# A change to a kernel

A Trainium2 kernel in raw Bass. Each change is traced through the code before it is run; then its result is given, and at the end why.

## The inputs

From the reference program:

~~~python
D_MODEL = 1024
BATCH = 1
SEQ = 512
DEPTH = 1
HEAD_DIM = 64
N_HEADS_SB = 8
N_HEADS_FOX = 8
D_SB = N_HEADS_SB * HEAD_DIM
D_FOX = N_HEADS_FOX * HEAD_DIM
D_MIX = D_SB + D_FOX
D_IN = 3 * D_SB + 3 * D_FOX + N_HEADS_FOX
D_FF = 2816
D_PLE = 256
BLOCK_Q = 128
EPS = 1e-6
FFN_RES_WEIGHT = 0.5
FORGET_BIAS_INIT = 3.0
kernel_name = "hybrid_stickbreak_fox_macaron_block"
_drawn_inputs = setup_inputs
def setup_inputs(seed: int = 0) -> dict:
    key = jax.random.key(seed)
    ks = iter(jax.random.split(key, 32))
    def dense(shape, fan_in):
        return jax.random.normal(next(ks), (DEPTH,) + shape, jnp.float32) * (fan_in ** -0.5)
    def gain(dim):
        return 1.0 + 0.02 * jax.random.normal(next(ks), (DEPTH, dim), jnp.float32)
    inp = {}
    inp["x"] = jax.random.normal(next(ks), (BATCH, SEQ, D_MODEL), jnp.float32)
    inp["p"] = jax.random.normal(next(ks), (DEPTH, BATCH, SEQ, D_PLE), jnp.float32)
    inp["ffn1_pre_g"] = gain(D_MODEL)
    inp["ffn1_w_gate"] = dense((D_MODEL, D_FF), D_MODEL)
    inp["ffn1_w_up"] = dense((D_MODEL, D_FF), D_MODEL)
    inp["ffn1_w_down"] = dense((D_FF, D_MODEL), D_FF)
    inp["ffn1_post_g"] = gain(D_MODEL)
    inp["mix_pre_g"] = gain(D_MODEL)
    inp["w_in"] = dense((D_MODEL, D_IN), D_MODEL)
    inp["b_forget"] = FORGET_BIAS_INIT + 0.5 * jax.random.normal(next(ks), (DEPTH, N_HEADS_FOX), jnp.float32)
    inp["sb_group_g"] = gain(D_SB)
    inp["fox_group_g"] = gain(D_FOX)
    inp["w_out"] = dense((D_MIX, D_MODEL), D_MIX)
    inp["mix_post_g"] = gain(D_MODEL)
    inp["ffn2_pre_g"] = gain(D_MODEL)
    inp["ffn2_w_gate"] = dense((D_MODEL, D_FF), D_MODEL)
    inp["ffn2_w_up"] = dense((D_MODEL, D_FF), D_MODEL)
    inp["ffn2_w_down"] = dense((D_FF, D_MODEL), D_FF)
    inp["ffn2_post_g"] = gain(D_MODEL)
    inp["ple_pre_g"] = gain(D_MODEL)
    inp["w_ple_gate"] = dense((D_MODEL, D_MODEL), D_MODEL)
    inp["w_ple_proj"] = dense((D_PLE, D_MODEL), D_PLE)
    inp["ple_post_g"] = gain(D_MODEL)
    return inp
def setup_inputs(seed=0):
    import zlib
    import numpy as np
    out = dict(_drawn_inputs(seed))
    spreads = {}
    factors = {'ffn1_pre_g': 3.938,
     'ffn1_post_g': 5.565,
     'mix_pre_g': 3.333,
     'sb_group_g': 23.919,
     'fox_group_g': 24.442,
     'mix_post_g': 12.32,
     'ffn2_pre_g': 24.019,
     'ffn2_post_g': 37.685,
     'ple_pre_g': 33.9,
     'ple_post_g': 24.111}
    for name, (base, spread) in spreads.items():
        noise = np.random.default_rng([zlib.crc32(name.encode()), seed]).standard_normal(out[name].shape)
        drawn = base * np.exp(spread * noise) if base else spread * noise
        out[name] = __import__('jax').numpy.asarray(drawn.astype(out[name].dtype))
    for name, factor in factors.items():
        out[name] = (out[name] * factor).astype(out[name].dtype)
    return out
~~~

## The kernel

This version passes the check below. Parts that the changes do not touch are left out, as marked.

~~~python
import concourse.bass as bass
from concourse import mybir
from contextlib import ExitStack
P = 128
SEQ = 512
D = 1024
DC = D // P
FF = 2816
FC = FF // P
HEADS = 8
HD = 64
TILES = HEADS // 2
D_PLE = 256
TB = SEQ // P
EPS = 1e-6
MASKED = -1e30
GAINS = [("ffn1_pre_g", 8), ("ffn1_post_g", 8), ("mix_pre_g", 8), ("sb_group_g", 4), ("fox_group_g", 4),
# ... lines 18 to 26 left out
UP_UNITS = STEPS * STEP_UNITS
DOWN_UNITS = 2 * FC
# ... lines 29 to 38 left out
U_UP = [0, UP_UNITS + DOWN_UNITS + TILES * TILE_UNITS + OUT_UNITS]
U_DOWN = [u + UP_UNITS for u in U_UP]
U_MIX = U_DOWN[0] + DOWN_UNITS
U_OUT = U_MIX + TILES * TILE_UNITS
U_PAIR = U_OUT + PARTS
UNITS = U_DOWN[1] + DOWN_UNITS
# ... lines 45 to 58 left out
def build(nc, t, out):
    f32, f32r = mybir.dt.float32, mybir.dt.float32r
    ALU, ACT, AX = mybir.AluOpType, mybir.ActivationFunctionType, mybir.AxisListType.X
    MUL, ADD, SUB, MAX, MIN = ALU.mult, ALU.add, ALU.subtract, ALU.max, ALU.min
    def ds(start, size):
        return bass.ds(start, size)
    with ExitStack() as ctx:
        def sb(name, shape, dt=f32):
            return ctx.enter_context(nc.sbuf_tensor(name, shape, dt))
        def sem(name):
            return ctx.enter_context(nc.semaphore(name))
        def plain(ap):
            return ap.bitcast(f32)
        xT = sb("xT", [P, DC, SEQ])
        xg = sb("xg", [P, 2, DC, SEQ], f32r)
        big = sb("big", [P, 2 * FC, SEQ], f32r)
        w_raw = sb("w_raw", [P, SLOTS, 4 * P])
        w_r = sb("w_r", [P, 2, SLOTS, 4 * P], f32r)
        scratch = sb("scratch", [P, 6912])
        acc = sb("acc", [P, 2, SEQ])
        sq = sb("sq", [P, 2, SEQ])
        rms = sb("rms", [P, 2, SEQ])
        gains = sb("gains", [P, GAIN_ROWS])
        ident = sb("ident", [P, P])
        ones = sb("ones", [P, P])
        const_r = sb("const_r", [P, 5, P], f32r)
        f4 = sb("f4", [P, SEQ], f32r)
        pick = sb("pick", [P, 2, HEADS])
        b_col = sb("b_col", [HEADS, 1])
        eps_col = sb("eps_col", [P, 1])
        stat = sb("stat", [P, 4, TB])
# ... lines 90 to 99 stand in the diff
        pt_r = [wide[:, 2 + i, :] for i in range(2)]
        w_ple = [big[:, 0:PLE_UNITS, :], big[:, FC:FC + PLE_UNITS, :]]
        pT_r = [xg[:, i, DC - 2:DC, :] for i in range(2)]
        gu = [scratch[:, i * SEQ:(i + 1) * SEQ] for i in range(4)]
        y_low = scratch[:, 2048:4096].rearrange("p (c n) -> p c n", n=SEQ)
        ple_raw = gu[0:2]
        sig = gu
        g_post = scratch[:, 2048:3072]
        p_in = scratch[:, 5120:6144].rearrange("p (b n) -> p b n", n=D_PLE)
        pT = [scratch[:, 4096 + i * SEQ:4096 + (i + 1) * SEQ] for i in range(2)]
        e_tok = [w_raw[:, i, :] for i in range(TB)] + [scratch[:, 4096 + i * SEQ:4096 + (i + 1) * SEQ] for i in range(TB)]
        y_sb = scratch[:, 2560:6656].rearrange("p (c n) -> p c n", n=SEQ)
        x_in = scratch[:, 2560:6656].rearrange("p (b n) -> p b n", n=D)
        hold = scratch[:, 0:3072].rearrange("p (c n) -> p c n", n=SEQ)
        el = scratch[:, 3072:4352]
        spf = scratch[:, 4352:5632]
        pr = scratch[:, 5632:6912]
        wf_raw = scratch[:, 6656:6720].rearrange("p (k n) -> p k n", n=HEADS)
        gains_in = scratch[0:GAIN_ROWS, 1536:1536 + P]
        const_in = scratch[:, 0:5 * P].rearrange("p (i n) -> p i n", n=P)
        scan_ones = el[0:HEADS, 0:SEQ]
        fz, fa, fl = (spf[0:HEADS, 0:SEQ], spf[0:HEADS, SEQ:2 * SEQ], pr[0:HEADS, 0:SEQ])
        bank = [ctx.enter_context(nc.psum_tensor(f"bank{i}", [P, SEQ], f32)) for i in range(8)]
        Z, O_BANK, G_BANK, L_BANKS, T_BANK = bank[0:3], bank[3], bank[4], [bank[5], bank[6]], bank[7]
        gains_loaded, b_loaded, wf_loaded, p_loaded = map(sem, ("gains_loaded", "b_loaded", "wf_loaded", "p_loaded"))
        first_gains_loaded = sem("first_gains_loaded")
        x_loaded = [sem(f"x_loaded{i}") for i in range(2)]
        raw_loaded = [sem(f"raw_loaded{i}") for i in range(SLOTS)]
        raw_loaded_2nd = [sem(f"raw_loaded_2nd{i}") for i in range(SLOTS)]
        w_hi, w_lo, w_used = sem("w_hi"), sem("w_lo"), sem("w_used")
        zeroed, consts, const_hi = sem("zeroed"), sem("consts"), sem("const_hi")
        gains_t, gains_ready, x_t = sem("gains_t"), sem("gains_ready"), sem("x_t")
        x_ready, xg_hi, xg_lo = sem("x_ready"), sem("xg_hi"), sem("xg_lo")
        squared, acc_zero, added, summed, ln_done, rms_ready = map(sem, (
            "squared", "acc_zero", "added", "summed", "ln_done", "rms_ready"))
# ... lines 135 to 140 stand in the diff
            "hold_ready", "qk_hi", "qk_lo", "v_t", "v_hi", "v_lo"))
        z_done, absz, exp_z, lnz, sp_full, sp_hi, sp_lo, tri_done, a_exp, a_hi, a_lo = map(sem, (
            "z_done", "absz", "exp_z", "lnz", "sp_full", "sp_hi", "sp_lo", "tri_done", "a_exp", "a_hi", "a_lo"))
        aug_ready, l_done, neg_max, p_exp, rcp, p_scaled, pt_done, pt_hi, pt_lo = map(sem, (
            "aug_ready", "l_done", "neg_max", "p_exp", "rcp", "p_scaled", "pt_done", "pt_hi", "pt_lo"))
        o_done, o_hi, o_out = sem("o_done"), sem("o_hi"), sem("o_out")
        part_hi, part_lo = sem("part_hi"), sem("part_lo")
        fox_done, y_half, y_out = sem("fox_done"), sem("y_half"), sem("y_out")
        p_t, p_copied, p_hi, p_lo = sem("p_t"), sem("p_copied"), sem("p_hi"), sem("p_lo")
        ple_loaded = [sem(f"ple_loaded{i}") for i in range(2)]
        ple_hi, ple_lo, g_post_loaded = sem("ple_hi"), sem("ple_lo"), sem("g_post_loaded")
        e_done, e_copied, gate_done, sig_done, e_out, e_squared, eg_out = map(sem, (
            "e_done", "e_copied", "gate_done", "sig_done", "e_out", "e_squared", "eg_out"))
        pre_ln, pre_ready, post_sum, post_ln, post_ready = map(sem, (
            "pre_ln", "pre_ready", "post_sum", "post_ln", "post_ready"))
        xt_done, out_ready = sem("xt_done"), sem("out_ready")
        out_stored = [sem(f"out_stored{i}") for i in range(4)]
        block = ctx.enter_context(nc.Block())
        @block.sync
        def _(sp):
            def load_gains(names, loaded):
                for name, rows in names:
                    sp.dma_start(gains_in[GAIN_AT[name]:GAIN_AT[name] + rows, :],
# ... lines 164 to 166 left out
            def load_x(half):
                c = slice(512 * half, 512 * half + 512)
# ... lines 169 to 171 left out
            def load_unit(u, slot, src, k, size=4 * P):
                if not isinstance(u, int) or u >= SLOTS:
                    sp.wait_ge(w_lo, u - SLOTS + 1)
                dst = w_raw[:, slot, 0:size].rearrange("p (k n) -> p k n", k=k)
                sp.dma_start(dst, src).then_inc(raw_loaded[slot], 16)
            def load_up(f):
                w = [t[f"ffn{f + 1}_w_{kind}"][0].rearrange("(k p) n -> p k n", p=P) for kind in ("gate", "up")]
                def step_unit(s, j):
                    q, kind = divmod(j, 2)
                    load_unit(U_UP[f] + STEP_UNITS * s + j, j % SLOTS,
                              w[kind][:, 2 * q:2 * q + 2, ds(s * 256, 256)], 2)
# ... lines 183 to 206 left out
            def load_down(f):
                w = t[f"ffn{f + 1}_w_down"][0].rearrange("(k p) n -> p k n", p=P)
                def step(s):
                    for j in range(4):
                        half, c = divmod(j, 2)
                        load_unit(U_DOWN[f] + 4 * s + j, j,
# ... lines 213 to 228 left out
                for j in range(TAIL_UNITS):
# ... lines 230 to 232 left out
                    u = U_DOWN[f] + 4 * BODY_STEPS + j
# ... lines 234 to 239 left out
            for j, (kp, cp) in enumerate(MIX_FIRST):
                u = U_MIX + j
                sp.wait_ge(w_lo, u - SLOTS + 1)
                c0, c1 = MIX_PAIRS[cp]
                for k, loaded in enumerate((raw_loaded, raw_loaded_2nd)):
                    sp.dma_start(w_raw[:, u % SLOTS, 256 * k:256 * k + 256].rearrange("p (c n) -> p c n", c=2),
                                 w_six[:, 2 * kp + k, c0:c1 + 1:c1 - c0, 0:P]).then_inc(loaded[u % SLOTS], 16)
            with sp.Fori(1, TILES) as tile:
                for j in range(TILE_UNITS):
                    c, kh = divmod(j, 2)
                    load_unit(U_MIX + TILE_UNITS * tile + j, j % SLOTS,
# ... lines 251 to 254 left out
            for i in range(DC // 2):
                u = U_PAIR + PAIR_UNITS * i
                c = slice(2 * P * i, 2 * P * (i + 1))
# ... lines 258 to 274 left out
        def _(pool):
# ... lines 276 to 288 left out
            pool.memset(plain(f4[:, :]), 0.0).then_inc(consts, 1)
# ... lines 290 to 292 left out
                                          pattern=[[-sign, m.shape[-1]]], channel_multiplier=sign)
            select(ident[:, :], 1, ALU.not_equal, 1.0).then_inc(consts, 1)
            select(const_in[:, 0, :], 1, ALU.not_equal, 1.0).then_inc(consts, 1)
            select(const_in[:, 1, :], 1, ALU.is_ge, 0.0).then_inc(consts, 1)
            select(const_in[:, 3, :], -1, ALU.is_gt, MASKED).then_inc(consts, 1)
            select(const_in[:, 4, :], 1, ALU.is_ge, MASKED).then_inc(consts, 1)
            for i in range(4):
                if i % 2:
                    pool.wait_ge(consts, 9 + i)
                select(pick[:, i // 2, :], 1, ALU.not_equal, 1.0, base=-32 * i).then_inc(consts, 1)
            def add_squares(n, chunks=DC):
                if n:
                    pool.wait_ge(summed, n)
                pool.memset(acc[:, 0, :], 0.0).then_inc(acc_zero, 1)
                pool.wait_ge(acc_zero, n + 1)
                for k in range(chunks):
                    at = 8 * n + k
                    pool.wait_ge(squared, at + 1)
                    if at:
# ... lines 312 to 318 stand in the diff
            add_squares(N_MIX_POST, DC - 2)
            add_squares(N_FFN2_PRE)
            add_squares(N_PLE_PRE)
        CONSTS = 13
        def w_slot(p, slot, first, size=P):
            return w_r[:, p, slot, first:first + size]
        @block.scalar
        def _(act):
            def split_hi(u, slot, after=None):
                if after is not None:
                    act.wait_ge(w_used, after)
                if isinstance(u, int):
                    act.wait_ge(raw_loaded[slot], 16 * (u // SLOTS + 1))
                    if U_MIX <= u < U_MIX + TILE_UNITS:
                        act.wait_ge(raw_loaded_2nd[slot], 16 * ((u - U_MIX) // SLOTS + 1))
                else:
                    act.wait_ge(raw_loaded[slot], u)
                act.activation(w_slot(0, slot, 0, 4 * P), w_raw[:, slot, :], ACT.Copy).then_inc(w_hi, 1)
            def ahead(base, i, stride, j):
# ... lines 338 to 344 left out
            def squares(at, src, rows=slice(0, P), par=0):
                if not isinstance(at, int) or at >= 2:
                    act.wait_ge(added, at - 1)
                act.activation(sq[rows, par, :], src, ACT.Square).then_inc(squared, 1)
# ... lines 349 to 353 left out
            def prep(stage, n, gain, used, between=None):
                g = GAIN_AT[gain]
                if used:
                    act.wait_ge(w_used, used)
                for k in range(DC):
                    act.wait_ge(x_ready, DC * stage + k + 1)
                    act.activation(xg[:, 0, k, :], xT[:, k, :], ACT.Copy, scale=gains[:, g + k:g + k + 1]).then_inc(xg_hi, 1)
# ... lines 361 to 363 left out
            def up(f, pre_bank):
                n = N_FFN1_PRE if f == 0 else N_FFN2_PRE
                def step(s, first=False, p_copy=False):
                    for j in range(EARLY if first else 0, STEP_UNITS):
                        ahead(U_UP[f], s, STEP_UNITS, j)
                        if p_copy and j == 5:
                            for c in range(2):
                                act.wait_ge(p_t, c + 1)
                                act.activation(pT[c], bank[6 + c][:, :], ACT.Copy).then_inc(p_copied, 1)
# ... lines 373 to 378 left out
                    for a in range(2):
                        at = 2 * s + (2 * STEPS * f + a + 1)
                        act.wait_ge(h_f, at)
                        act.activation(H[0][:, ds(2 * s + a, 1), :], gu[2 + a].unsqueeze(1), ACT.Copy).then_inc(h_hi_s, 1)
# ... lines 383 to 386 left out
            def split_ple(i, slot, used):
                act.wait_ge(w_used, used)
                act.wait_ge(ple_loaded[slot], 8 * (i - slot) + 16)
                act.activation(w_ple[0][:, ds(i, 1), :], ple_raw[slot].unsqueeze(1), ACT.Copy).then_inc(ple_hi, 1)
            def down(f):
                n = N_FFN1_POST if f == 0 else N_FFN2_POST
                base = U_DOWN[f] + 4 * BODY_STEPS
                act.preload_act_table_set("natural_log_exp_and_others")
                def step(s):
                    if f == 1:
                        for i in range(2):
                            split_ple(2 * s - 2 + i, i, U_DOWN[f] + 4 * s)
                    for j in range(4):
                        ahead(U_DOWN[f], s, 4, j)
                for j in range(4):
                    ahead(U_DOWN[f], 0, 4, j)
                if f == 1:
                    act.wait_ge(p_copied, 2)
                    act.wait_ge(w_used, U_DOWN[1])
                    for c in range(2):
                        act.activation(pT_r[0][:, c, :], pT[c], ACT.Copy).then_inc(p_hi, 1)
# ... lines 408 to 414 left out
                for m in range(4):
                    if m == 3:
                        act.wait_ge(w_used, base + 4)
                    else:
                        act.wait_ge(y_done, 6 * f + m + 1)
                    squares(8 * n + m, bank[m + 4][:, :], par=m % 2)
                for j in range(4, 7):
                    ahead(base, 0, 4, j)
                if f == 1:
                    for i in range(2):
                        split_ple(PLE_UNITS - 2 + i, i, base + 6)
                for m in range(4, 8):
                    if m == 7:
                        act.wait_ge(w_used, base + 8)
                    else:
                        act.wait_ge(y_done, 6 * f + m)
                    squares(8 * n + m, bank[m - 4][:, :], par=m % 2)
                ahead(base, 0, 4, 7)
                factor(n, 0, bank[4], D)
# ... lines 434 to 441 stand in the diff
            def mixer_start():
                for j in range(EARLY, 9):
                    ahead(U_MIX, 0, TILE_UNITS, j)
                    if j == EARLY:
                        act.wait_ge(wf_zero, 2)
                        act.wait_ge(wf_loaded, 16)
                        act.activation(wf_r[0].rearrange("p a (k n) -> p (a k) n", n=P)[:, :, 0:HEADS], wf_raw,
                                       ACT.Copy).then_inc(wf_hi, 1)
                factor(N_MIX_PRE, 0, bank[2], D)
                qk_split(0, 0)
                act.wait_ge(f4_ready, 1)
                act.wait_ge(b_loaded, 16)
                act.activation(fa, fz, ACT.Abs, bias=b_col[:, :]).then_inc(f_act, 1)
                act.wait_ge(f_act, 1)
                act.activation(fa, fa, ACT.Exp, scale=-1.0).then_inc(f_act, 1)
                act.wait_ge(f_act, 2)
                act.activation(fa, fa, ACT.Ln, bias=1.0).then_inc(f_act, 1)
                ahead(U_MIX, 0, TILE_UNITS, 9)
                act.wait_ge(f_step, 4)
                act.activation(f4[0:HEADS, :], fl, ACT.Copy).then_inc(f_act, 1)
                act.wait_ge(f_act, 4)
                act.activation(f4[64:64 + HEADS, :], plain(f4[0:HEADS, :]), ACT.Copy, scale=-1.0).then_inc(f_act, 1)
                qk_split(0, 1)
                act.wait_ge(f_step, 5)
                act.activation(f4[96:96 + HEADS, :], plain(f4[32:32 + HEADS, :]), ACT.Copy, scale=-1.0).then_inc(f_act, 1)
                ahead(U_MIX, 0, TILE_UNITS, 10)
                v_split(0, 0)
                ahead(U_MIX, 0, TILE_UNITS, 11)
            def mixer_tile(j, more):
                for hh in range(2):
                    hd = 2 * j + hh
                    rows = slice(HD * hh, HD * hh + HD)
                    def unit(x):
                        if more:
                            ahead(U_MIX + TILE_UNITS, j, TILE_UNITS, 6 * hh + x)
                        elif x % 2 == 0:
                            for r, b in zip(PART_AT[hh][x // 2], PART_BANKS[hh][x // 2]):
                                act.wait_ge(w_used, U_OUT + r + 1)
                                act.activation(xg[:, 0, r, :], bank[b][:, :], ACT.Copy).then_inc(part_hi, 1)
# ... lines 481 to 489 left out
                    for b in range(3):
                        c = slice(512 * b, 512 * b + Z_W[b])
                        act.wait_ge(sp_full, 3 * hd + b + 1)
                        act.activation(sp_r[0][:, c], spf[:, c], ACT.Copy).then_inc(sp_hi, 1)
                    if hh == 0:
# ... lines 495 to 502 left out
                    for i, b in enumerate((3, 2, 0)):
# ... lines 504 to 507 left out
                    for b in range(3):
                        c = slice(512 * b, 512 * b + Z_W[b])
                        act.activation(el[:, c], Z[b][:, 0:Z_W[b]], ACT.Exp).then_inc(a_exp, 1)
                        act.wait_ge(a_exp, 3 * hd + b + 2)
                        act.activation(sp_r[0][:, c], el[:, c], ACT.Copy).then_inc(a_hi, 1)
# ... lines 513 to 515 left out
                    if hh == 1 and more:
                        qk_split(j + 1, 0)
                        qk_split(j + 1, 1)
                    def out_hi(kind, gain):
                        act.wait_ge(o_done, 2 * hd + kind + 2)
                        g = gains[rows, ds(GAIN_AT[gain] + j, 1)]
                        act.activation(oT[0][rows, ds(j + 4 * kind, 1), :], O_BANK[rows, :].unsqueeze(1), ACT.Copy,
                                       scale=g).then_inc(o_hi, 1)
                        squares(8 * N_SB + 2 * hd + kind, O_BANK[rows, :], rows, kind)
                    out_hi(0, "sb_group_g")
                    for b in range(3):
                        c = slice(512 * b, 512 * b + Z_W[b])
                        act.wait_ge(pt_done, 3 * hd + b + 1)
                        act.activation(pt_r[0][:, c], (T_BANK, L_BANKS[1], L_BANKS[0])[b][:, 0:Z_W[b]],
                                       ACT.Copy).then_inc(pt_hi, 1)
                    unit(4)
                    if hh == 1 and more:
# ... lines 533 to 536 left out
            act.activation(const_r[:, :, :], const_in, ACT.Copy).then_inc(const_hi, 1)
# ... lines 538 to 551 left out
            prep(1, N_MIX_PRE, "mix_pre_g", U_DOWN[0], early(U_MIX, TILE_UNITS))
# ... lines 553 to 572 left out
            def e_copy(r):
                act.wait_ge(e_done, r + 1)
                half, b = divmod(r, TB)
                act.activation(e_tok[TB * half + b], bank[PROJ_BANK[r]][:, :], ACT.Copy).then_inc(e_copied, 1)
# ... lines 577 to 613 left out
        def _(dve):
            def lo_of(at, slot):
                dve.wait_ge(w_hi, at)
                dve.tensor_tensor(w_slot(1, slot, 0, 4 * P), w_raw[:, slot, :], plain(w_slot(0, slot, 0, 4 * P)),
                                  SUB).then_inc(w_lo, 1)
# ... lines 619 to 627 left out
            def add(n_zero, at, slot=0, rows=slice(0, P), par=0):
# ... lines 629 to 632 left out
                dve.tensor_tensor(acc[rows, slot, :], acc[rows, slot, :], sq[rows, par, :], ADD).then_inc(added, 1)
            def low(stage, k, gain):
                g = GAIN_AT[gain]
                dve.wait_ge(xg_hi, DC * stage + k + 1)
                dve.scalar_tensor_tensor(xg[:, 1, k, :], xT[:, k, :], gains[:, g + k:g + k + 1],
                                         plain(xg[:, 0, k, :]), MUL, SUB).then_inc(xg_lo, 1)
# ... lines 639 to 660 left out
            def up(f):
                n = N_FFN1_PRE if f == 0 else N_FFN2_PRE
                def step(s, st, first=False):
# ... lines 664 to 669 left out
                    dve.wait_ge(w_used, done)
# ... lines 671 to 679 left out
                    for a in range(2):
                        at = 2 * s + (2 * STEPS * f + a + 1)
                        dve.wait_ge(h_hi_s, at)
                        dve.tensor_tensor(H[1][:, ds(2 * s + a, 1), :], gu[2 + a].unsqueeze(1),
                                          plain(H[0][:, ds(2 * s + a, 1), :]), SUB).then_inc(h_lo_s, 1)
# ... lines 685 to 688 left out
            def ple_lo_row(i, slot):
                dve.wait_ge(ple_hi, i + 1)
                dve.tensor_tensor(w_ple[1][:, ds(i, 1), :], ple_raw[slot].unsqueeze(1), plain(w_ple[0][:, ds(i, 1), :]),
                                  SUB).then_inc(ple_lo, 1)
            def down(f):
                n = N_FFN1_POST if f == 0 else N_FFN2_POST
                base = U_DOWN[f] + 4 * BODY_STEPS
                for j in range(4):
                    ahead(U_DOWN[f], 0, 4, j)
                if f == 1:
                    for c in range(2):
                        dve.wait_ge(p_hi, c + 1)
                        dve.tensor_tensor(pT_r[1][:, c, :], pT[c], plain(pT_r[0][:, c, :]), SUB).then_inc(p_lo, 1)
                with dve.Fori(1, BODY_STEPS) as s:
# ... lines 703 to 705 left out
                    for j in range(4):
                        ahead(U_DOWN[f], s, 4, j)
                zero_acc(n, 0)
                if f == 1:
                    for i in range(2):
                        ple_lo_row(2 * BODY_STEPS - 2 + i, i)
                for j in range(4):
                    ahead(base, 0, 4, j)
                for m in range(4):
                    add(n + 1, 8 * n + m, par=m % 2)
                    dve.tensor_copy(y_low[:, m, :], bank[m + 4][:, :]).then_inc(y_copied, 1)
                for j in range(4, 7):
                    ahead(base, 0, 4, j)
                if f == 1:
                    for i in range(2):
                        ple_lo_row(PLE_UNITS - 2 + i, i)
                for m in range(4, 8):
                    add(n + 1, 8 * n + m, par=m % 2)
                ahead(base, 0, 4, 7)
            def hold_tile_column(c, src):
# ... lines 726 to 734 stand in the diff
                dve.tensor_tensor(v_r[name][1], (T_BANK, O_BANK)[kind][:, :], plain(v_r[name][0]), SUB).then_inc(v_lo, 1)
            def aug_rows(hd):
                for i in range(2):
                    dve.tensor_scalar(aug[i], plain(f4[:, :]), pick[:, i, ds(hd, 1)], pick[:, 1 - i, ds(hd, 1)],
                                      MUL, ADD).then_inc(aug_ready, 1)
            def mixer_start():
                for j in range(EARLY, 9):
                    ahead(U_MIX, 0, TILE_UNITS, j)
                    if j == EARLY:
                        dve.wait_ge(wf_hi, 1)
                        cols = [w.rearrange("p a (k n) -> p (a k) n", n=P)[:, :, 0:HEADS] for w in wf_r]
                        dve.tensor_tensor(cols[1], wf_raw, plain(cols[0]), SUB).then_inc(wf_lo, 1)
                dve.memset(scan_ones, 1.0).then_inc(f_step, 1)
                dve.wait_ge(rms_ready, N_MIX_PRE + 1)
                dve.memset(acc[:, 0, :], 0.0).then_inc(acc_zero, 1)
                dve.memset(acc[:, 1, :], 0.0).then_inc(acc_zero, 1)
                def hold_pair(cp):
                    dve.wait_ge(w_used, U_MIX + MIX_FIRST.index((3, cp)) + 1)
                    for c in MIX_PAIRS[cp]:
# ... lines 754 to 762 left out
                dve.tensor_tensor(fz, fz, fa, SUB).then_inc(f_step, 1)
# ... lines 764 to 768 left out
                dve.tensor_tensor(f4[32:32 + HEADS, :], fl, plain(f4[0:HEADS, :]), SUB).then_inc(f_step, 1)
                ahead(U_MIX, 0, TILE_UNITS, 9)
# ... lines 771 to 774 left out
                ahead(U_MIX, 0, TILE_UNITS, 10)
                v_split(0, 0)
                ahead(U_MIX, 0, TILE_UNITS, 11)
            def mixer_tile(j, more):
                for hh in range(2):
                    hd = 2 * j + hh
                    rows = slice(HD * hh, HD * hh + HD)
                    def unit(x):
                        if more:
                            ahead(U_MIX + TILE_UNITS, j, TILE_UNITS, 6 * hh + x)
                        elif x % 2 == 0:
                            for r, b in zip(PART_AT[hh][x // 2], PART_BANKS[hh][x // 2]):
                                dve.wait_ge(part_hi, r + 1)
                                dve.tensor_tensor(xg[:, 1, r, :], bank[b][:, :], plain(xg[:, 0, r, :]), SUB).then_inc(part_lo, 1)
                                ahead(U_OUT, 0, 0, r)
                    def project_out(g):
                        if more:
                            dve.wait_ge(w_used, U_MIX + TILE_UNITS + 6 * hh + 2 * g + 2 + TILE_UNITS * j)
                            hold_tile_column(3 * hh + g, G_BANK[:, :])
                    for b in range(3):
                        c = slice(512 * b, 512 * b + Z_W[b])
                        dve.wait_ge(lnz, 3 * hd + b + 1)
                        dve.scalar_tensor_tensor(spf[:, c], Z[b][:, 0:Z_W[b]], 0.0, el[:, c], MAX, ADD).then_inc(sp_full, 1)
                    for b in range(3):
                        c = slice(512 * b, 512 * b + Z_W[b])
                        dve.wait_ge(sp_hi, 3 * hd + b + 1)
                        dve.tensor_tensor(sp_r[1][:, c], spf[:, c], plain(sp_r[0][:, c]), SUB).then_inc(sp_lo, 1)
                    if hh == 0:
# ... lines 803 to 811 left out
                    def normalise(i, b):
                        lb, at, w = L_AT[b]
                        c = slice(512 * lb + at, 512 * lb + at + w)
# ... lines 815 to 819 left out
                    for i, b in enumerate((3, 2, 0)):
# ... lines 821 to 825 left out
                    for b in range(3):
                        c = slice(512 * b, 512 * b + Z_W[b])
                        dve.wait_ge(a_hi, 3 * hd + b + 1)
                        dve.tensor_tensor(sp_r[1][:, c], el[:, c], plain(sp_r[0][:, c]), SUB).then_inc(a_lo, 1)
                    normalise(3, 1)
                    if more or hh == 0:
# ... lines 832 to 835 left out
                    if hh == 1 and more:
                        qk_split(j + 1, 0)
                        qk_split(j + 1, 1)
                    def out_lo(kind, gain):
                        at = 8 * N_SB + 2 * hd + kind
                        dve.wait_ge(o_hi, 2 * hd + kind + 1)
                        dve.wait_ge(squared, at + 1)
                        dve.scalar_tensor_tensor(oT[1][rows, ds(j + 4 * kind, 1), :].squeeze(1), O_BANK[rows, :],
                                                 gains[rows, ds(GAIN_AT[gain] + j, 1)],
                                                 plain(oT[0][rows, ds(j + 4 * kind, 1), :].squeeze(1)), MUL, SUB).then_inc(o_out, 1)
                        add(N_FOX + 1, at, slot=kind, rows=rows, par=kind)
                    out_lo(0, "sb_group_g")
                    for b in range(3):
                        c = slice(512 * b, 512 * b + Z_W[b])
                        dve.wait_ge(pt_hi, 3 * hd + b + 1)
                        dve.tensor_tensor(pt_r[1][:, c], (T_BANK, L_BANKS[1], L_BANKS[0])[b][:, 0:Z_W[b]],
                                          plain(pt_r[0][:, c]), SUB).then_inc(pt_lo, 1)
                    unit(4)
                    if hh == 1 and more:
# ... lines 855 to 879 left out
            into_x(1, N_FFN1_POST, "ffn1_post_g", lambda m: y_low[:, m, :] if m < 4 else bank[m - 4][:, :],
                   "mix_pre_g", early(U_MIX, TILE_UNITS))
# ... lines 882 to 886 left out
            for i in range(DC // 2):
# ... lines 888 to 895 left out
                dve.wait_ge(w_used, base + 1)
# ... lines 897 to 900 left out
                for a in range(2):
                    if a == 0:
                        dve.wait_ge(fox_done, i + 1)
                    else:
                        dve.wait_ge(w_used, base + 3)
# ... lines 906 to 937 left out
        def _(pe):
            def product(dst, w_hi_ap, w_lo_ap, m_hi, m_lo, start, stop):
                pe.matmul(dst, w_hi_ap, m_hi, start=start, stop=False, skip_group_check=True)
                pe.matmul(dst, w_lo_ap, m_hi, start=False, stop=False, skip_group_check=True)
                return pe.matmul(dst, w_hi_ap, m_lo, start=False, stop=stop, skip_group_check=True)
            def blocks(dst, slot, col, m_hi, m_lo, start, stop):
                return product(dst, w_slot(0, slot, col), w_slot(1, slot, col), m_hi, m_lo, start, stop)
            def first_blocks(k_at, dsts, slot, cols):
                pe.wait_ge(xg_hi, k_at + 1)
                for dst, col in zip(dsts, cols):
                    pe.matmul(dst, w_slot(0, slot, col), xg[:, 0, 0, :], start=True, stop=False, skip_group_check=True)
                    pe.matmul(dst, w_slot(1, slot, col), xg[:, 0, 0, :], start=False, stop=False, skip_group_check=True)
                pe.wait_ge(xg_lo, k_at + 1)
                for dst, col in zip(dsts, cols):
                    pe.matmul(dst, w_slot(0, slot, col), xg[:, 1, 0, :], start=False, stop=False, skip_group_check=True)
# ... lines 953 to 963 left out
            def up(f, stage):
                n = N_FFN1_PRE if f == 0 else N_FFN2_PRE
                def step(s, st, number):
                    for q in range(4):
                        for kind in range(2):
                            j = 2 * q + kind
# ... lines 970 to 978 left out
                            for kk in range(2):
# ... lines 980 to 985 left out
                                for a in range(2):
                                    last = blocks(bank[4 * st + 2 * kind + a][:, :], j % SLOTS, 256 * kk + P * a,
                                                  xg[:, 0, k, :], xg[:, 1, k, :], k == 0, k == DC - 1)
                            last.then_inc(w_used, 1)
# ... lines 990 to 1012 left out
            def down(f):
                n = N_FFN1_POST if f == 0 else N_FFN2_POST
                def unit(u, slot, chunk, half, start=False, stop=False):
# ... lines 1016 to 1022 left out
                    last.then_inc(w_used, 1)
                if f == 1:
                    pe.wait_ge(p_copied, 2)
                for j in range(4):
# ... lines 1027 to 1029 left out
                    unit(U_DOWN[f] + j, j, c, half, start=c == 0)
                with pe.Fori(1, BODY_STEPS) as s:
                    for j in range(4):
                        unit(U_DOWN[f] + j + 4 * s, j, 2 * s + j % 2, j // 2)
                for j in range(TAIL_UNITS):
                    half, c = divmod(j, 2 * TAIL_STEPS)
                    u = U_DOWN[f] + 4 * BODY_STEPS + j
# ... lines 1037 to 1039 left out
            def mixer_start():
                started = set()
                pe.wait_ge(y_copied, 4)
                for j, (kp, cp) in enumerate(MIX_FIRST):
                    pe.wait_ge(w_lo, U_MIX + j + 1)
                    for kk in range(2):
                        k = 2 * kp + kk
                        if j == 0 and k == 0:
                            started.update((0, 1))
                            first_blocks(DC, [bank[MIX_BANK[c]][:, :] for c in range(2)], U_MIX % SLOTS, [0, P])
                            continue
                        pe.wait_ge(xg_lo, DC + k + 1)
                        for cc in range(2):
                            c = MIX_PAIRS[cp][cc]
# ... lines 1054 to 1059 left out
                            last = blocks(bank[MIX_BANK[c]][:, :], (U_MIX + j) % SLOTS, 256 * kk + P * cc,
                                          xg[:, 0, k, :], xg[:, 1, k, :], k == 0, k == DC - 1)
                    last.then_inc(w_used, 1)
                    if j == 8:
                        sum_rows(N_MIX_PRE, bank[2])
                        pe.wait_ge(xg_lo, 2 * DC)
                        pe.wait_ge(wf_lo, 1)
                        wf = [w.rearrange("p a (k n) -> p (a k) n", n=P) for w in wf_r]
                        for k in range(DC):
                            last = product(bank[3][:, :], wf[0][:, k, :], wf[1][:, k, :], xg[:, 0, k, :], xg[:, 1, k, :],
                                           k == 0, k == DC - 1)
                        last.then_inc(f_done, 1)
                pe.wait_ge(f4_ready, 1)
                pe.wait_ge(hold_ready, 5)
                v_transpose(0)
            def v_transpose(kind):
                c, b = ((2, T_BANK), (5, O_BANK))[kind]
                for s in range(TB):
                    last = pe.transpose(b[:, s * P:(s + 1) * P], hold[:, c, s * P:(s + 1) * P], ident[:, :])
                last.then_inc(v_t, 1)
# ... lines 1080 to 1086 stand in the diff
                        for kh in halves:
                            x = 6 * hh + 2 * g + kh
                            pe.wait_ge(w_lo, U_MIX + TILE_UNITS + x + 1 + TILE_UNITS * j)
                            if kh == 0:
                                pe.wait_ge(hold_ready, 6 + 3 * hh + g + 6 * j)
                            for kk in range(4):
                                k = 4 * kh + kk
                                last = blocks(G_BANK[:, :], x % SLOTS, P * kk, xg[:, 0, k, :], xg[:, 1, k, :],
                                              k == 0, k == DC - 1)
                            last.then_inc(w_used, 1)
                    def parts(x):
                        if more:
                            return
                        for r, b in zip(PART_AT[hh][x], PART_BANKS[hh][x]):
                            pe.wait_ge(w_lo, U_OUT + r + 1)
                            if b == 7:
                                pe.wait_ge(v_lo, 2 * TILES - 1)
                            if b == 0:
                                pe.wait_ge(a_exp, 3 * hd + 2)
                            if b == 4 and r:
                                pe.wait_ge(part_lo, r - 1)
                            for k in range(TILES - 1):
# ... lines 1109 to 1137 stand in the diff
                    pe.wait_ge(aug_ready, 2 * hd + 2)
                    logits(3).then_inc(l_done, 1)
                    logits(2)
                    logits(0).then_inc(l_done, 1)
                    if hh == 0:
                        pe.wait_ge(hold_ready, 6 * j + 6)
                        pe.wait_ge(o_out, 2 * hd + 1)
                        v_transpose(1)
                    project(0)
                    parts(0)
                    pe.wait_ge(sp_lo, 3 * hd + 3)
                    for c in range(TB):
                        b, at, w = Z_AT[c]
                        for jc in range(c, TB):
                            jb, jat, jw = Z_AT[jc]
                            off = at + (jc - c) * P
                            lhs = tri_r if jc == c else full_r
                            for part in range(2):
# ... lines 1156 to 1162 left out
                    def weigh(v, a):
                        for c in range(TB):
                            b, at, w = Z_AT[c]
                            first = 512 * b + at
                            last = product(O_BANK[:, c * P:SEQ], v[0][:, c * P:(c + 1) * P], v[1][:, c * P:(c + 1) * P],
# ... lines 1168 to 1171 left out
                    if hh == 0:
                        pe.wait_ge(v_lo, 2 * j + 2)
                    weigh(v_r["v_sb"], sp_r)
                    pe.wait_ge(p_scaled, 4 * hd + 4)
                    if not more:
                        pe.wait_ge(part_lo, PART_AT[hh][0][-1] + 1)
# ... lines 1178 to 1183 left out
                                first = 512 * lb + lat + c * P
                                last = pe.transpose(tbank[:, at + (q - c) * P:at + (q - c + 1) * P],
                                                    pr[:, first:first + P], ident[:, :])
                        last.then_inc(pt_done, 1)
                    project(2)
                    parts(2)
                    if hh == 1 and more:
                        pe.wait_ge(pt_lo, 3 * hd + 1)
                        pe.wait_ge(hold_ready, 6 * j + 9)
                        v_transpose(0)
                    pe.wait_ge(pt_lo, 3 * hd + 3)
                    pe.wait_ge(o_out, 2 * hd + 2)
                    weigh(v_r["v_fx"], pt_r)
            pe.wait_ge(consts, CONSTS)
            pe.wait_ge(first_gains_loaded, 16)
            rows = GAINS[0][1]
            pe.transpose(bank[7][:, 0:rows], gains_in[0:rows, :], ident[0:rows, 0:rows]).then_inc(gains_t, 1)
            x_in_transpose(0)
# ... lines 1202 to 1207 stand in the diff
                mixer_tile(j, True)
            mixer_tile(TILES - 1, False)
            pe.wait_ge(part_lo, PARTS)
            for i in range(DC // 2):
                base = U_PAIR + PAIR_UNITS * i
                banks = bank[4 * (i % 2):4 * (i % 2) + 4]
                if i == 0:
                    pe.wait_ge(o_out, 2 * HEADS)
                if i == 1:
                    pe.wait_ge(ln_done, N_FOX + 1)
                if i >= 2:
                    pe.wait_ge(y_out, 2 * i - 2)
                pe.wait_ge(w_lo, base + 1)
                for a in range(2):
                    for part in range(2):
                        pe.matmul(banks[a][:, :], ident_r, xg[:, part, 2 * i + a, :], start=part == 0, stop=False,
                                  skip_group_check=True)
                    last = blocks(banks[a][:, :], base % SLOTS, P * a, oT[0][:, TILES - 1, :], oT[1][:, TILES - 1, :],
                                  False, True)
                last.then_inc(w_used, 1)
                if i == 0:
                    pe.wait_ge(o_out, 2 * HEADS + 1)
                for q in range(2):
# ... lines 1231 to 1237 left out
                    last.then_inc(w_used, 1)
# ... lines 1239 to 1247 left out
            for r in range(2 * TB):
                half, b = divmod(r, TB)
                tok = slice(b * P, (b + 1) * P)
# ... lines 1251 to 1255 left out
                for k in range(2):
                    last = product(bank[PROJ_BANK[r]][:, :], pT_r[0][:, k, tok], pT_r[1][:, k, tok],
                                   w_ple[0][:, 2 * half + k, :], w_ple[1][:, 2 * half + k, :], k == 0, k == 1)
                last.then_inc(e_done, 1)
            def gate(r, k):
                b, half = divmod(r, 2)
                tok = slice(b * P, (b + 1) * P)
                row = 4 + 2 * k + half
                last = product(bank[GATE_BANK[r]][:, :], xg[:, 0, k, tok], xg[:, 1, k, tok], w_ple[0][:, row, :],
# ... lines 1265 to 1297 left out
def kernel(**inputs):
# ... lines 1299 to 1303 left out
    for name in NAMES:
        arrays[f"in_{name}"] = np.ascontiguousarray(inputs[name])
        tensors[name] = nc.dram_tensor(f"in_{name}", arrays[f"in_{name}"].shape, mybir.dt.float32, kind="ExternalInput").ap()
    out = nc.dram_tensor("out_x", (1, SEQ, D), mybir.dt.float32, kind="ExternalOutput").ap()
# ... lines 1308 to 1310 left out
~~~

## The check

Each version is built for the chip and then run in the instruction-level simulator with its race detector on. The run must end, and the outputs must be finite and agree with the reference within bounds. A version can fail by a data race, a semaphore race, a deadlock, NaN or inf, wrong values, a read of memory that it has not written, or a refusal by the build. The simulator fills memory that was never written with NaN and refuses most reads of bytes that still belong to an earlier tile.

## Change 1, to the kernel above

~~~diff
--- before.py
+++ after.py
@@ -90,10 +90,14 @@
         cols = sb("cols", [P, 4, TB])
         ident_r, tri_r, full_r, mask_sb, mask_fx = (const_r[:, i, :] for i in range(5))
         H = [big[:, 0:FC, :], big[:, FC:2 * FC, :]]
-        qk = {n: [big[:, 2 * i + p, :] for p in range(2)] for i, n in enumerate(["q_sb", "k_sb", "q_fx", "k_fx"])}
-        v_r = {n: [big[:, 8 + 2 * i + p, :] for p in range(2)] for i, n in enumerate(["v_sb", "v_fx"])}
-        aug = [big[:, 12 + i, :] for i in range(2)]
-        wf_r = [big[:, 14:16, :], big[:, 16:18, :]]
+        halves = [slice(HD * hh, HD * hh + HD) for hh in range(2)]
+        k_pad = [[big[:, 4 * hh + p, :] for p in range(2)] for hh in range(2)]
+        q_pad = [[big[:, 4 * hh + 2 + p, :] for p in range(2)] for hh in range(2)]
+        q_sb = [big[:, 8 + p, :] for p in range(2)]
+        k_fx = [big[:, 10 + p, :] for p in range(2)]
+        v_r = {n: [big[:, 12 + 2 * i + p, :] for p in range(2)] for i, n in enumerate(["v_sb", "v_fx"])}
+        aug = [big[:, 16 + i, :] for i in range(2)]
+        wf_r = [big[:, 30:32, :], big[:, 32:34, :]]
         oT = [big[:, 18:26, :], big[:, 26:34, :]]
         wide = big[:, 34:44, :].rearrange("p r n -> p (r n)").rearrange("p (i n) -> p i n", n=Z_COLS)
         sp_r = [wide[:, i, :] for i in range(2)]
@@ -135,6 +139,7 @@
         gate_out, up_out, silu_done, h_f, h_hi_s, h_lo_s = map(sem, (
             "gate_out", "up_out", "silu_done", "h_full", "h_hi", "h_lo"))
         y_done, y_copied, y_scaled = sem("y_done"), sem("y_copied"), sem("y_scaled")
+        pad_zero = sem("pad_zero")
         wf_zero, wf_hi, wf_lo, f_done, f_step, f_act, f4_ready = map(sem, (
             "wf_zero", "wf_hi", "wf_lo", "f_done", "f_step", "f_act", "f4_ready"))
         hold_ready, qk_hi, qk_lo, v_t, v_hi, v_lo = map(sem, (
@@ -312,7 +317,10 @@
                         pool.wait_ge(added, at)
                     pool.tensor_tensor(acc[:, 0, :], acc[:, 0, :], sq[:, k % 2, :], ADD).then_inc(added, 1)
             add_squares(N_FFN1_PRE)
-            pool.wait_ge(w_used, U_MIX)
+            pool.wait_ge(w_used, U_DOWN[0] + 24)
+            for hh in range(2):
+                pool.memset(plain(big[halves[1 - hh], 4 * hh:4 * hh + 4, :]), 0.0).then_inc(pad_zero, 1)
+            pool.wait_ge(pad_zero, 2)
             for p in range(2):
                 pool.memset(plain(wf_r[p]), 0.0).then_inc(wf_zero, 1)
             add_squares(N_MIX_PRE)
@@ -434,8 +442,10 @@
             def qk_split(tile, kind):
                 first = isinstance(tile, int) and tile == 0
                 act.wait_ge(hold_ready, (2, 4)[kind] if first else 6 * tile + 3 * kind + 2)
-                for name, c in ((("q_sb", 0), ("k_sb", 1)), (("q_fx", 3), ("k_fx", 4)))[kind]:
-                    act.activation(qk[name][0], hold[:, c, :], ACT.Copy).then_inc(qk_hi, 1)
+                full, c, pads, cp = ((q_sb, 0, k_pad, 1), (k_fx, 4, q_pad, 3))[kind]
+                act.activation(full[0], hold[:, c, :], ACT.Copy).then_inc(qk_hi, 1)
+                for hh in range(2):
+                    act.activation(pads[hh][0][halves[hh], :], hold[halves[hh], cp, :], ACT.Copy).then_inc(qk_hi, 1)
             def v_split(tile, kind):
                 act.wait_ge(v_t, 2 * tile + kind + 1)
                 act.activation(v_r[("v_sb", "v_fx")[kind]][0], (T_BANK, O_BANK)[kind][:, :], ACT.Copy).then_inc(v_hi, 1)
@@ -726,9 +736,13 @@
                 scale = HD ** -0.5 if c in (0, 3) else 1.0
                 dve.scalar_tensor_tensor(hold[:, c, :], src, scale, rms[:, 0, :], MUL, MUL).then_inc(hold_ready, 1)
             def qk_split(tile, kind):
-                for i, (name, c) in enumerate(((("q_sb", 0), ("k_sb", 1)), (("q_fx", 3), ("k_fx", 4)))[kind]):
-                    dve.wait_ge(qk_hi, 4 * tile + (2 * kind + i + 1))
-                    dve.tensor_tensor(qk[name][1], hold[:, c, :], plain(qk[name][0]), SUB).then_inc(qk_lo, 1)
+                full, c, pads, cp = ((q_sb, 0, k_pad, 1), (k_fx, 4, q_pad, 3))[kind]
+                dve.wait_ge(qk_hi, 6 * tile + (3 * kind + 1))
+                dve.tensor_tensor(full[1], hold[:, c, :], plain(full[0]), SUB).then_inc(qk_lo, 1)
+                for hh in range(2):
+                    dve.wait_ge(qk_hi, 6 * tile + (3 * kind + hh + 2))
+                    dve.tensor_tensor(pads[hh][1][halves[hh], :], hold[halves[hh], cp, :], plain(pads[hh][0][halves[hh], :]),
+                                      SUB).then_inc(qk_lo, 1)
             def v_split(tile, kind):
                 name = ("v_sb", "v_fx")[kind]
                 dve.wait_ge(v_hi, 2 * tile + kind + 1)
@@ -1080,7 +1094,6 @@
             def mixer_tile(j, more):
                 for hh in range(2):
                     hd = 2 * j + hh
-                    rows = slice(HD * hh, HD * hh + HD)
                     def project(g, halves=(0, 1)):
                         if not more:
                             return
@@ -1109,29 +1122,27 @@
                                 last = blocks(bank[b][:, :], (U_OUT + r) % SLOTS, P * k, oT[0][:, k, :], oT[1][:, k, :],
                                               k == 0, k == TILES - 2)
                             last.then_inc(w_used, 1)
-                    if hh == 0:
-                        pe.wait_ge(qk_lo, 4 * j + 2)
+                    pe.wait_ge(qk_lo, 6 * j + 2 + hh)
                     pe.wait_ge(a_exp, 3 * hd + 1)
                     if not more and hh == 1:
                         pe.wait_ge(part_lo, PART_AT[1][0][0])
-                    kt, qt = qk["k_sb"], qk["q_sb"]
+                    kt = k_pad[hh]
                     for b in range(3):
                         for c in Z_BANKS[b]:
                             _, at, w = Z_AT[c]
                             dst = Z[b][:, at:at + w]
-                            product(dst, kt[0][rows, c * P:(c + 1) * P], kt[1][rows, c * P:(c + 1) * P],
-                                    qt[0][rows, c * P:SEQ], qt[1][rows, c * P:SEQ], at == 0, False)
+                            product(dst, kt[0][:, c * P:(c + 1) * P], kt[1][:, c * P:(c + 1) * P],
+                                    q_sb[0][:, c * P:SEQ], q_sb[1][:, c * P:SEQ], at == 0, False)
                             last = pe.matmul(Z[b][:, at:at + P], ident_r, mask_sb, start=False, stop=True, skip_group_check=True)
                         last.then_inc(z_done, 1)
-                    if hh == 0:
-                        pe.wait_ge(qk_lo, 4 * j + 4)
+                    pe.wait_ge(qk_lo, 6 * j + 5 + hh)
                     def logits(b):
                         lb, at, w = L_AT[b]
                         lbank = L_BANKS[lb % 2]
                         dst = lbank[:, at:at + w]
-                        qf, kf = qk["q_fx"], qk["k_fx"]
-                        product(dst, qf[0][rows, b * P:(b + 1) * P], qf[1][rows, b * P:(b + 1) * P],
-                                kf[0][rows, 0:w], kf[1][rows, 0:w], at == 0, False)
+                        qf = q_pad[hh]
+                        product(dst, qf[0][:, b * P:(b + 1) * P], qf[1][:, b * P:(b + 1) * P],
+                                k_fx[0][:, 0:w], k_fx[1][:, 0:w], at == 0, False)
                         pe.matmul(dst, aug[0][:, b * P:(b + 1) * P], aug[1][:, 0:w], start=False, stop=False, skip_group_check=True)
                         return pe.matmul(lbank[:, at + b * P:at + (b + 1) * P], ident_r, mask_fx, start=False, stop=True,
                                          skip_group_check=True)
@@ -1202,6 +1213,7 @@
             pe.wait_ge(const_hi, 1)
             up(0, 0)
             down(0)
+            pe.wait_ge(pad_zero, 2)
             mixer_start()
             pe.sem_inc(o_done, 1)
             with pe.Fori(0, TILES - 1) as j:
~~~

### Trace

1. The hunks in order.
   - Layout of `big`: `k_pad`/`q_pad` take rows 0-7, `q_sb` 8-9, `k_fx` 10-11, `v_r` 12-15, `aug` 16-17. `wf_r` moves from 14-17 to 30-33.
   - A semaphore `pad_zero` is added.
   - Pool: the wait `w_used >= U_MIX` becomes `U_DOWN[0] + 24`. Two memsets of half-partitions of rows 0-7 come next, then a self-wait, then the `wf_r` memsets.
   - ACT `qk_split`: three copies per kind instead of two, two of them on 64 partitions.
   - DVE `qk_split`: three subtractions, with `qk_hi` waits at 6 per tile.
   - PE `mixer_tile`: `rows` is dropped, `qk_lo` waits are re-counted per head, and the matmuls contract over 128 rows.
   - PE: `pe.wait_ge(pad_zero, 2)` before `mixer_start()`.

2. Is `w_used >= U_DOWN[0] + 24` late enough for rows 0-7? The rows are H[0] chunks 0-7. `unit(U_DOWN[f] + j + 4 * s, j, 2 * s + j % 2, j // 2)` spends four units on chunks 2s and 2s+1, both halves. Units 0-23 are steps 0 to 5, hence chunks 0-11. Each unit ends in `last.then_inc(w_used, 1)`, and the Trainium skill, on the TensorEngine, says matmuls complete in program order. Chunks 0-7 are finished after 16 units, so 24 covers them.

3. The tighter case is `wf_r`. Rows 30-33 are H[1] rows 22+8 to 22+11, that is chunks 8-11. Chunk 11 has its last read in unit 23 (s=5, j=3), the 24th unit. The threshold is exact and sufficient. Earlier ACT and DVE writes of H precede the matmuls that read them, so these memsets follow those writes too.

4. Does moved `wf_r` collide with `oT[1]` (rows 26-33)? Rows 30-33 are its fox indices 4-7, written by `out_lo` for kind 1. That write waits on `o_hi`, whose ACT copy waits `o_done >= 2 * hd + kind + 2`. PE raises that after `weigh`, which follows the `f_done` matmuls reading `wf_r` on the same queue. The write is therefore behind the read.
   First writers of `wf_r` are the two memsets (`wf_zero` 2), then ACT after `act.wait_ge(wf_zero, 2)`, then DVE after `wf_hi`, then PE after `wf_lo`.

5. The removed `U_MIX` wait also stood in front of `add_squares(N_MIX_PRE)`. Could Pool now clear `acc` early? `add_squares` has `if n: pool.wait_ge(summed, n)`. That holds the memset until the preceding norm's column sum has read `acc`, whatever `w_used` says. The `acc_zero` increment that follows is ordered by the same wait after DVE's earlier one, since that sum needs DVE's additions. No second writer becomes concurrent.

6. Zero halves. hh=0 clears partitions 64-127 of rows 0-3; hh=1 clears 0-63 of rows 4-7. `k_pad[0]` is rows 0,1 and `q_pad[0]` rows 2,3; `k_pad[1]` is 4,5 and `q_pad[1]` 6,7. Every padded row thus has one half from the memset and the other from `pads[hh][...][halves[hh], :]`. PE reads after `pad_zero` 2. Across tiles, the printed code writes only the live halves again, so the zeros persist. Writing zeros through `plain(...)` into an f32r tensor has a sibling in `plain(wf_r[p])`, whose columns beyond 8 also feed f32r matmuls. Disjoint partitions also mean that ACT's pad copies do not conflict with the memset.

7. Counts. ACT raises `qk_hi` to 1 (full), 2 (pad 0), 3 (pad 1) for kind 0, then 4, 5, 6 for kind 1. DVE waits on `6 * tile + (3 * kind + 1)` and then `+ hh + 2`: 1, 2, 3, 4, 5, 6 at tile 0, and 7 to 12 at tile 1. `qk_lo` follows the same order.
   PE's Z phase waits `6 * j + 2 + hh`: 2 for head 0 (full and pad 0), 3 for head 1. The logits wait `6 * j + 5 + hh`: 5, then 6. At the last tile, j=3, they are 20, 21, 23 and 24; the splits called for tiles 0 to 3 raise `qk_lo` to 24. ACT makes its three copies of a kind with no DVE wait between them, so no cycle arises.

8. Column choice: kind 0 uses hold columns 0 and 1 as q_sb and k_sb; kind 1 uses 4 and 3 as k_fx and q_fx. The `hold_ready` thresholds keep the same pairs, and for later tiles `6 * tile + 5` covers columns 0 to 4. DVE's last `qk_hi` wait in a kind covers the pad 1 copy, so DVE cannot overwrite `hold` beneath ACT's reads.

9. Values. For hh=0, `k_pad[0]` holds k on partitions 0-63 and zero above, against a full `q_sb`. The upper products are zero times finite values, so the sum is the former 64-row product. Logits likewise pair `q_pad[hh]` with full `k_fx`. All three hi/lo terms use zero-padded weights, and PSUM start flags are unchanged.

10. Reuse across tiles: head 1 of tile j reads `q_sb`, `k_fx` and its pads before `qk_split(j + 1, ...)`. ACT's `sp_r` reuse comes after `z_done`-dependent work, closing the Z reads. Some ACT lines just before `qk_split` are left out, logits(1)'s included; but the call sits at the same point as before, and the old head-1 logits had to be finished by then for the same full-width rewrite. Nothing new is read after them.

11. Legality: the 64-partition operands start at 0 or 64, and DVE's two SBUF inputs share a start quadrant, which the Trainium skill asks for on the VectorEngine. The printed matmul lines no longer need `rows`; the parameter `halves` of `project` shadows the outer list only inside it. `aug` and `v_fx`, now over the old `wf_r` rows, are H[0] chunks 14-17, long consumed before their mixer writes. No SBUF is added.

12. Weighing: no fault emerged. The riskiest access is the early `wf_r` memset over H[1] chunks 8-11, closed by `pool.wait_ge(w_used, U_DOWN[0] + 24)` exactly at chunk 11's last unit. The next is PE's read of the zero halves, closed by `pe.wait_ge(pad_zero, 2)`. The forecast is a pass, with slight doubt over left-out lines.

Verdict before the run: it passes the check (chance of passing: 92 in 100).

### Result

The version passed the check. It also gave the right result on a Trainium2 chip.

## Why change 1 passed

A near version failed with a data race:

~~~text
RaceCondition: Serialization hazard (Pool instruction with Q7 core 0 writing SBUF partitions 64-79 then Pool instruction with Q7 core 4 writing SBUF partitions 64-79): the earlier instruction is Pool instruction #34 and engine Pool is only synchronized with Pool instructions through #33 when the current instruction issues; two Q7 cores both reading, or both writing, the same 16 SBUF partitions at the same time can corrupt data and hang the Pool engine (seen on trn2 hardware). Make the Pool engine wait for the earlier instruction's completion before it issues the current one.
Earlier instruction:
[cut]
~~~

From that version to this one:

~~~diff
--- before.py
+++ after.py
@@ -321,4 +321,5 @@
             for hh in range(2):
                 pool.memset(plain(big[halves[1 - hh], 4 * hh:4 * hh + 4, :]), 0.0).then_inc(pad_zero, 1)
+            pool.wait_ge(pad_zero, 2)
             for p in range(2):
                 pool.memset(plain(wf_r[p]), 0.0).then_inc(wf_zero, 1)
~~~

The easiest place to break was Pool's clearing of the zero halves. The memset for `hh=0` writes `halves[1]`, partitions 64-127, so its operand starts at 64. The message counts Q7 cores from that start, which gives core 0 partitions 64-79. `pool.memset(plain(wf_r[p]), 0.0)` starts at 0 and spans 128 partitions, so core 4 writes 64-79. The bytes differ, being rows 0-3 against rows 30-33 of `big`, but two cores share one partition group.

The Trainium skill's GPSIMD page says that consecutive Pool instructions are not a barrier between cores and asks for a wait on the producer's semaphore. The message supplies the deciding rule: two cores both writing the same 16 partitions at once can corrupt data and hang the engine.

`pool.wait_ge(pad_zero, 2)` on Pool is that wait. Both pad memsets have finished before a `wf_r` memset issues. The near version lacks only this line. Its message names core 0, then core 4, on partitions 64-79, with Pool synchronized only through #33. The pair is likely the `hh=0` memset and the first `wf_r` memset; the later instruction's text is cut. The `hh=1` memset starts at 0 and spans 0-63, so it never reaches 64-79.

The trace in hindsight. The forecast was right. It rested on steps 2 to 9, whose reuse thresholds and counts hold when recounted: chunk 11 ends in the 24th unit, and `qk_lo` reaches 24. The trace listed the self-wait in step 1 but never asked what it protects, so the Q7 core hazard stayed unexamined and step 12 ranked other accesses as riskiest. Steps 2 and 3 leaned on the left-out body of `unit`, step 4 on a left-out `o_done` increment, and step 10 on left-out ACT lines and the older rewrite. The simulator and chip runs showed no fault from those places in this version.

To carry over. When a change adds Pool instructions on part of the partitions, count the Q7 cores from each operand's start partition. Check that a completion wait or an explicit drain stands before any later Pool instruction in which another core also reads, or also writes, the same 16 partitions as the earlier one did, even where the bytes differ.
